# A change to a kernel

A Trainium2 kernel in raw Bass. Each change is traced through the code before it is run; then its result is given, and at the end why.

## The inputs

From the reference program:

~~~python
D_MODEL = 1024
BATCH = 1
SEQ = 1024
DEPTH = 2
N_MIXERS = 3
POOL_WINDOWS = (2, 4, 8, 16)
POOL_GROUPS = len(POOL_WINDOWS)
POOL_GROUP_DIM = D_MODEL // POOL_GROUPS
SGU_CHUNK = 128
SGU_WIDTH = D_MODEL
SGU_HEAD_DIM = 128
SGU_HEADS = SGU_WIDTH // SGU_HEAD_DIM
MLA_HEADS = 16
MLA_Q_LORA = 256
MLA_KV_LORA = 128
MLA_NOPE = 128
MLA_ROPE = 64
MLA_V = 128
ROPE_THETA = 10000.0
Q_BLOCK = 128
D_FF = 4 * D_MODEL
RMS_EPS = 1e-6
LN_EPS = 1e-5
MAX_POS_OFFSET = 4096
N_POOL_LAYERS = len(range(0, DEPTH, N_MIXERS))
N_SGU_LAYERS = len(range(1, DEPTH, N_MIXERS))
N_MLA_LAYERS = len(range(2, DEPTH, N_MIXERS))
DEPTH_2 = 1
GRID_W = 64
HEAD_DIM = 64
D_MIX = D_MODEL
A_HEADS = 8
A_KV_HEADS = 2
B_HEADS = 8
A_WIDTH = A_HEADS * HEAD_DIM
A_KV_WIDTH = A_KV_HEADS * HEAD_DIM
B_WIDTH = B_HEADS * HEAD_DIM
SPLITS = (A_WIDTH, A_KV_WIDTH, A_KV_WIDTH, A_WIDTH, B_WIDTH, B_WIDTH, B_WIDTH, B_WIDTH)
D_IN = sum(SPLITS)
AXIS_DIM = HEAD_DIM // 2
ROPE_PAIRS = AXIS_DIM // 2
def setup_inputs(seed=0):
    out = dict(first_inputs(seed))
    for name, value in second_inputs(seed + 1).items():
        if name != "x":
            out[name + "_2"] = value
    return out
def setup_inputs(seed=0):
    import zlib
    import numpy as np
    out = dict(_drawn_inputs(seed))
    spreads = {}
    factors = {'sgu_ln_g': 4.222,
     'sgu_ln_b': 8.0,
     'sgu_b_s': 2.808,
     'norm_gain_2': 8.0,
     'q_norm_a_2': 8.0,
     'k_norm_a_2': 8.0,
     'na_rpb_2': 35.89,
     'final_norm_gain_2': 7.776}
    for name, (base, spread) in spreads.items():
        noise = np.random.default_rng([zlib.crc32(name.encode()), seed]).standard_normal(out[name].shape)
        drawn = base * np.exp(spread * noise) if base else spread * noise
        out[name] = __import__('jax').numpy.asarray(drawn.astype(out[name].dtype))
    for name, factor in factors.items():
        out[name] = (out[name] * factor).astype(out[name].dtype)
    return out
~~~

## The kernel

This version passes the check below. Parts that the changes do not touch are left out, as marked.

~~~python
import concourse.bass as bass
import numpy as np
from concourse import mybir
F32 = mybir.dt.float32
F32R = mybir.dt.float32r
ALU = mybir.AluOpType
ACT = mybir.ActivationFunctionType
AX_X = mybir.AxisListType.X
P = 128
S = 1024
D = 1024
KT = D // P
NH = 2
H = S // NH
# ... lines 15 to 23 left out
HD = 64
QT = S // P
GRID = 64
# ... lines 27 to 36 left out
PRODUCTS = (("S1", "T1", "D", True), ("A11", "B11", "A", True), ("S2", "T2", "B", True), ("S3", "T3", "C", True),
            ("A12", "B21", "A", False), ("A22", "T4", "C", False), ("S4", "B22", "D", False))
# ... lines 39 to 58 left out
STEPS = ("start opening prepare ahead split weights_lo ada mods norm pool up down values normalise_v spatial gates mix "
         "resplit spill project rotation heads v_a silu plain vals attend_start attend attend_end split_x last_unit last "
         "combine first_up first_tile fetch ops fast fetched_ada fetched_split finish").split()
class Tally:
    def __init__(self):
        self.n = dict.fromkeys("u w c uc un a d t h b q s st n sp ada mod x g o ol r v v2 vg f".split(), 0)
# ... lines 65 to 67 left out
    def __call__(self, name, more=0):
        v = self.n[name] + more
        return self.reg * self.per[name] + v if self.reg is not None and self.per.get(name) else v
# ... lines 71 to 73 left out
    def masked(self, e):
        v = ((self.n["v"] // PAIR - 4) * 2 + e + 1) * MASK_PARTS
        return self.reg * 2 * MASK_PARTS + v if self.reg is not None else v
    def loads(self, n, first=0, ahead=0):
        v = (self.n["v"] // PAIR + 1 + ahead - first) * n
        return self.reg * (self.per["v"] // PAIR * n) + v if self.reg is not None else v
    def fill(self):
        v = self.n["u"] // STAGES + 1
        return self.reg * (self.per["u"] // STAGES) + v if self.reg is not None else v
# ... lines 83 to 91 left out
def reach(eng, sem, count):
    if not isinstance(count, int) or count > 0:
        eng.wait_ge(sem, count)
def build(nc, x_in, cols_in, const_in, ada_w, pool_w, sgu_in, sgu_ws, sgu_bs, sgu_out, w1, w2,
          rope_in, mask_in, w_in2, rpb, w_out2, out):
    top = [(nc.sbuf_base + 31) // 32 * 32]
    def sb(name, shape, dt=F32, at=None):
        size = 4 * int(np.prod(shape[1:]))
        where = top[0] if at is None else at
        if at is None:
# ... lines 102 to 115 left out
    both = sb("both", [P, 4])
# ... lines 117 to 120 left out
    X = sb("X", [P, KT, S])
# ... lines 122 to 167 left out
    PH = sb("PH", [P, 2, PAD + S], at=m_at + 4 * H)
    PS = sb("PS", [P, 2, PAD + S], at=m_at + 4 * H + 8 * (PAD + S))
# ... lines 170 to 177 left out
    QX = nc.dram_tensor("q_heads", (2, 16, HD, S), F32).ap()
    KX = nc.dram_tensor("k_heads", (2, 12, HD, S), F32).ap()
    VX = nc.dram_tensor("v_heads", (12, S, 2, HD), F32).ap()
    NF, NI = 14 * GRID, 9 * GRID
    BX = nc.dram_tensor("position_bias", (8, P, NF + NI), F32).ap()
    OH = sb("OH", [P, SLOTS, H], F32R, at=m_at)
    OL = sb("OL", [P, SLOTS, H], F32R, at=m_at + 4 * SLOTS * H)
    copies = [sb(f"TA{i}", [P, H], at=x_at + at * S) for i, at in enumerate((20, 22, 24, 30, 12))]
    squared = [sb(f"TB{i}", [P, H], at=t_at + at * S) for i, at in enumerate((4, 6, 10, 12))]
# ... lines 187 to 213 left out
    OS = sb("OS", [P, 2, H], at=acc_at + S // 2)
    x_saved = nc.dram_tensor("x_saved", (D, S), F32).ap()
    hidden = nc.dram_tensor("hidden", (F // P, NH, P, 2 * H), F32).ap()
    PS_ALL = nc.alloc_psum_tensor("banks", [P, 8, H], F32)
    A, Dn, B6, B7 = PS_ALL[:, 0:2, :], PS_ALL[:, 2:6, :], PS_ALL[:, 6, :], PS_ALL[:, 7, :]
# ... lines 219 to 225 left out
    def half(hf):
        return slice(hf * H, (hf + 1) * H)
    def value_bank(c, t):
        return PS_ALL[:, ((0, 1, 3, 4, 5, 6, 7, 2), (0, 1, 3, 4, 5, 2, 0, 1))[c][t], :]
    def normed_tile(which, n):
        return X[:, n % KT, half(n // KT)] if which in (1, 3) else NB[:, n % 4, :]
    def up_bank(i):
        return A[:, i % A_BANKS, :]
# ... lines 234 to 242 left out
    def fast_bank(name, g):
        return PS_ALL[:, {"A": 1, "B": 3, "C": 4, "D": (0, 5)[g % 2]}[name], :]
# ... lines 245 to 251 left out
        kk, hf = {"B11": (k, 0), "B21": (KH2 + k, 0), "B22": (KH2 + k, 1), "T4": (k, 1)}[name]
        return Hhi[:, kk, half(hf)], Hlo[:, kk, half(hf)]
    def operand_at(base, q):
        slot, at = (base, q) if q < 4 else (1 - base, q - 4)
# ... lines 256 to 267 left out
    def sum_place(name, k):
        kk, hf = {"T1": (k, 0), "T3": (k, 1), "T2": (KH2 + k, 1), "T4": (KH2 + k, 0)}[name]
        return X[:, kk, half(hf)]
    def sum_shift(l, name, k):
        at = 3 * KT + KH2 + k
        return {"T1": 0.0, "T3": shift_gap[:, k:k + 1], "T2": mod[:, l, at:at + 1], "T4": 0.0}[name]
    def ada_total(l, cc):
        return X[:, 2, :] if (l, cc) in ((0, 5), (1, 0), (1, 1)) else acc[:]
    def stats(hf):
        return (B6, A[:, 1, :])[hf]
# ... lines 278 to 293 left out
    def mod_columns(cc):
        return Dn[:, 0, cc * KT:cc * KT + KT] if cc < 2 else A[:, 0, cc * KT:cc * KT + KT]
# ... lines 296 to 300 left out
            return Whi[:, slot, :], Wlo[:, slot, :]
        return W4hi[:, c - 2, :], W4lo[:, c - 2, :]
    def head_bank(r):
        return PS_ALL[:, (0, 3, 4, 5)[r] if r < 4 else r % A_BANKS, :]
    def chain_steps(r, middle=False):
        if middle:
            return {5: (2,), 6: (4,)}.get(r, ())
        return {0: (), 1: (), 2: (), 3: (0,), 4: (1,), 5: (3,), 6: (5,)}.get(r, (r - 1,))
    def half_of(r):
        return r % 4 // 2 if r < 8 else r - 8
    sem = nc.alloc_semaphore
    cols_loaded, const_loaded = sem("cols_loaded"), sem("const_loaded")
    x_loaded = [sem(f"x_loaded{k}") for k in range(KT)]
    stage_in = [sem(f"stage_filled{i}") for i in range(STAGES)]
    unit_done = sem("unit_done")
    w_hi = sem("weight_hi")
# ... lines 317 to 323 stand in the diff
    std_ready, both_ready, std1_ready = sem("std_ready"), sem("both_ready"), sem("std1_ready")
    x_rescaled = sem("x_rescaled")
    r1_own, r1_ready = sem("r1_own"), sem("r1_ready")
    rstd_own, rstd_ready = sem("rstd_own"), sem("rstd_ready")
    x_sum, x_std, x_rstd = sem("x_sum"), sem("x_std"), sem("x_rstd")
    row_ready, row_copied = sem("row_ready"), sem("row_copied")
    x_paired, x_spread = sem("x_paired"), sem("x_spread")
    own_window, shift_ready = sem("own_window"), sem("shift_ready")
    pooled_g = sem("pooled_scaled")
    pool_w_loaded = sem("pool_w_loaded")
    ada_half, ada_sum, mod_done = sem("ada_half"), sem("ada_sum"), sem("mod_done")
    dve_own, c_ready, set_ready = sem("dve_own"), sem("c_ready"), sem("set_ready")
    gain_ready = sem("gain_ready")
    ws_loaded, ws_masked, bs_ready = sem("ws_loaded"), sem("ws_masked"), sem("bs_ready")
    x_stored, x_back, x_back_first = sem("x_stored"), sem("x_back"), sem("x_back_first")
    x_home = [sem(f"x_home{hf}") for hf in range(NH)]
# ... lines 340 to 354 left out
    rd_done, probs_scaled = sem("rd_done"), sem("probs_scaled")
# ... lines 356 to 358 left out
    o_ready, ot_done, os_done, mixed_done = sem("o_ready"), sem("ot_done"), sem("os_done"), sem("mixed_done")
# ... lines 360 to 369 left out
    def src_in(w, c):
        return w.rearrange("(k p) n -> p k n", p=P)[:, :, bass.ds(c * UC, UC)]
    def src_values(c, kh):
        return sgu_in.rearrange("(k p) n -> p k n", p=P)[:, 4 * kh:4 * kh + 4, D + c * H:D + (c + 1) * H]
    def src_w2(l, c):
        return w2[l].rearrange("(q p) n -> p q n", p=P)[:, bass.ds(c * FT, FT), :]
    def src_ada(l, cc, q):
        return ada_w[l].rearrange("(k p) n -> p k n", p=P)[:, 2 * q:2 * q + 2, bass.ds(cc * D, D)]
    src_pool = pool_w.rearrange("g (k p) n -> p (g k) n", p=P)
    def lagged(u, lag, kind, before):
        w = u - lag
        if w >= 0:
            return [(w, kind)]
        return [(w, before)] if before else []
# ... lines 384 to 386 left out
    def probs_t(x, u, kind, k, m):
        k += neighbourhood(u % QT)[0] // 2 if kind == "B" else 0
        return x[:, (u // 4) % 2, k:k + m, (u % 4) * P:(u % 4 + 1) * P]
    def key_tiles(kind, g):
        return range(KT) if kind == "A" else range(2 * (g % 2), 2 * (g % 2) + 6)
    def piece(n):
        return H if n % H == 0 else n // 2
    def width(kind, u):
        return S if kind == "A" else neighbourhood(u % QT)[1] * GRID
    def nothing(T, *_):
        pass
    def walk(eng, parts):
        do = {**dict.fromkeys(STEPS, nothing), **parts}
        T = Tally()
# ... lines 401 to 406 left out
        def split(src, kind=None):
# ... lines 408 to 417 left out
        def step(kind, nxt, counts, *args):
            if nxt is not None:
# ... lines 420 to 435 left out
        T.add(q=KT)
        do["pool"](T)
        T.add(u=21, ada=8, mod=4, w=2, c=1, b=16, g=1, d=16)
        T.n["un"] = T.n["u"]
        def mlp(l, with_ada, after, then):
# ... lines 441 to 444 left out
            early, late = {}, {}
            if with_ada:
                early = {p: ((0, 5), (1, 0), (1, 1))[(p - 1) // 4] + ((p - 1) % 4,) for p in range(1, 13)}
# ... lines 448 to 450 left out
            for p in range(PAIRS):
                if p in early:
                    stream.append(src_ada(*early[p]))
# ... lines 454 to 490 left out
            for p in range(PAIRS):
                unit = T.n["u"]
                fetch(3)
                if p in early:
                    if p > 1 and early[p][2] == 0:
                        mods(*early[p - 1][:2])
                    ada_ahead(*early[p])
                    fetch(3)
                elif p - 1 in early:
                    mods(*early[p - 1][:2])
# ... lines 501 to 519 left out
        T.add(sp=1)
# ... lines 521 to 523 left out
        T.add(sp=1)
# ... lines 525 to 527 left out
        T.add(a=1)
        split(src_values(1, 0))
        do["values"](T, 0, range(1, 8))
        T.add(a=7)
        split(src_values(1, 1))
        do["values"](T, 1, range(5))
        T.add(a=5)
        split(src_in(sgu_in, 0))
        do["values"](T, 1, range(5, 8))
        T.add(a=3, c=4)
# ... lines 538 to 548 left out
        T.add(h=2 * KT)
# ... lines 550 to 552 left out
        T.add(sp=1)
# ... lines 554 to 556 left out
        T.add(sp=1)
        norm(4)
        ahead = [src_in(w_in2, c) for c in range(1, 13)] + [src_in(w_out2, c) for c in range(4)]
        for T.lead in range(2):
            do["ahead"](T, ahead[T.lead])
        T.lead = 2
        def nxt(j):
            return ahead[j + T.lead]
# ... lines 565 to 567 left out
        T.add(c=-1)
        do["v_a"](T)
        T.add(a=2, c=1)
        step("silu", nxt(3), dict(a=4), 0)
        stores("vals", 0, P, P)
        T.add(d=8, o=8, ol=8)
# ... lines 574 to 583 left out
        do["ahead"](T, nxt(13))
        do["attend_start"](T)
        for kind in "AB":
            def pair(i, first=False, last=False, kind=kind):
                do["attend"](T, kind, i, ("A" if kind == "B" else None) if first else kind, last)
                T.add(v=PAIR, v2=2 * PAIR, vg=4)
            pair(0, first=True)
            T.loop(eng, 2, dict(v=PAIR, v2=2 * PAIR, vg=4), lambda i: pair(i + 1))
            pair(3, last=True)
# ... lines 593 to 599 left out
        do["last"](T)
        count_norm()
        T.add(x=2 * KT, d=16, h=2 * KT)
        do["finish"](T)
    def heads_of(kind, i, e):
        return (2 * i + e, i) if kind == "A" else (2 * i + e + 8, 2 * i + e + 4)
    def load_head(eng, T, kind, i, e, what, ahead=0):
        head, kv = heads_of(kind, i, e)
        if what == "v":
            reach(eng, o_ready, T("vg", 2 * e - 2 + 4 * ahead))
            eng.dma_start(VT[:, e].bitcast(F32), VX[bass.ds(kv, 1)]
                          .rearrange("a (k p) s d -> p (a k) (s d)", p=P)).then_inc(v_loaded[e], 16)
            return
        if what == "bias":
            eng.wait_ge(mask_loaded, 16)
            reach(eng, max_done, T("v", QT * (e - 1) + PAIR * ahead))
            eng.dma_start(bias[e][:], BX[bass.ds(2 * i + e, 1)].rearrange("a p n -> p (a n)")) \
                .then_inc(bias_loaded[e], 16)
            return
        reach(eng, s_ready, T("v", QT * (e - 1) + PAIR * ahead))
        if T.n["v"] == 0 and not ahead:
# ... lines 621 to 623 left out
        if what == "q":
            src = QX[:, bass.ds(head, 1), :, :].rearrange("s h p n -> s (h p) n")
        else:
            src = KX["kh kl".split().index(what), bass.ds(kv, 1), :, :].broadcast_to([2, HD, S])
        for s in range(2):
            eng.dma_start(buffer[s * HD:(s + 1) * HD, e, :].bitcast(F32), src[s]).then_inc(qk_loaded[e], 16)
    def needed(kind):
        return ("q", "kh", "kl", "v") if kind == "A" else ("q", "kh", "kl", "v", "bias")
    block = nc.Block()
    with block:
        @block.sync
        def _(sync):
# ... lines 636 to 642 left out
            def opening(T):
                for k in range(KT):
                    sync.dma_start(X[:, k, :], x_in[k * P:(k + 1) * P, :]).then_inc(x_loaded[k], 16)
# ... lines 646 to 657 left out
            def store_row(k, done):
                sync.wait_ge(d_free, done)
                sync.dma_start(x_saved[k * P:(k + 1) * P, :], X[:, k, :]).then_inc(x_stored, 16)
# ... lines 661 to 675 left out
            def reload_row(k):
                sync.dma_start(X[:, k, :], x_saved[k * P:(k + 1) * P, :]).then_inc(x_again[k], 16)
            def fast(T, l, p, base, unit, last):
# ... lines 679 to 681 left out
                if not last:
# ... lines 683 to 711 left out
            def spill(T):
                for k in range(KT):
                    sync.wait_ge(d_free, T("d", KT + k + 1 - 16))
                    sync.dma_start(x_saved[k * P:(k + 1) * P, :], X[:, k, :]).then_inc(x_stored, 16)
            def spatial(T):
                sync.wait_ge(mod_done, T("mod"))
                sync.dma_start(ws[:], sgu_ws.rearrange("h s t -> s h t")).then_inc(ws_loaded, 16)
                sync.dma_start(bs[:].rearrange("p h t -> p (h t)"),
                               bass.AP(sgu_bs.tensor, 0, [[0, P], [1, KT * P]])).then_inc(ws_loaded, 16)
            def split_x(T, hf):
                sync.wait_ge(x_stored, 16 * KT * T("sp"))
                for n, k in enumerate(LAST_SPLIT):
                    sync.wait_ge(lo_done, T("h", hf * KT + n + 1))
                    sync.dma_start(X[:, k, half(hf)], x_saved[k * P:(k + 1) * P, half(hf)]).then_inc(x_home[hf], 16)
            def project(T, j, gate, first, then=None):
                if first:
                    sync.wait_ge(x_stored, 16 * KT * T("sp"))
                    for k in range(KT):
                        sync.wait_ge(lo_done, T("h", k + 1 - KT))
                        sync.dma_start(X[:, k, :], x_saved[k * P:(k + 1) * P, :]).then_inc(x_back_first if k < FT else x_back, 16)
                for f in range(FT):
                    store_row(FT * j + f, T("d", 3 + f))
            def store(T, i, n_dma, lo, pairs):
                sync.wait_ge(out_hi, T("o", i + 1))
                if lo is not None:
                    sync.wait_ge(out_lo, T("ol", lo + 1))
                for dst, src in pairs:
                    sync.dma_start(dst, src).then_inc(slot_stored[(T.n["o"] + i) % SLOTS], 16)
# ... lines 740 to 742 left out
            def heads(T, what, j, nf):
                for i in range(2 * nf):
                    hf, f = i // nf, i % nf
                    hi, lo = out_slot(T, i)
                    if what == "q":
                        pairs = [(QX[s, 4 * j + 2 * f:4 * j + 2 * f + 2, :, half(hf)].rearrange("h p n -> (h p) n"), t)
                                 for s, t in enumerate((hi, lo))]
                    else:
                        pairs = [(KX[s, 2 * kv + r, :, half(hf)], t[HD * kv:HD * kv + HD])
                                 for s, t in enumerate((hi, lo)) for kv in range(2) for r in range(2)]
                    store(T, i, len(pairs), i, pairs)
            def plain(T, what, head):
                dst = QX if what == "q" else KX
                for i in range(4):
                    hf, f = i // 2, i % 2
                    hi, lo = out_slot(T, i)
                    store(T, i, 2, i, [(dst[s, head + 2 * f:head + 2 * f + 2, :, half(hf)].rearrange("h p n -> (h p) n"),
                                        t) for s, t in enumerate((hi, lo))])
            def vals(T, head, at, n):
                for i in range(QT):
# ... lines 763 to 765 left out
                    for s, t in enumerate((hi, lo)):
# ... lines 767 to 776 left out
            def attend_start(T):
                for e in range(2):
                    for what in ("q", "kh", "kl", "v"):
                        load_head(sync, T, "A", 0, e, what)
# ... lines 781 to 785 left out
            def attend(T, kind, i, before, last):
                following = ("B", 0) if last else (kind, i + 1)
                if before is not None:
# ... lines 789 to 791 left out
                if not (last and kind == "B"):
                    for what in ("q", "kh", "kl", "bias", "v"):
                        if what in needed(following[0]):
                            load_head(sync, T, *following, 0, what, ahead=1)
            def position_bias(h):
                for par in range(2):
                    for row, n, at in ((1 - par, 14, 0), (3 - par, 9, NF)):
                        src = bass.AP(rpb.tensor, (h * 15 + row) * 127 + 63, [[127, n], [-1, GRID], [1, GRID]])
                        dst = BX[h, par * GRID:(par + 1) * GRID, at:at + n * GRID].rearrange("c (r k) -> r c k", k=GRID)
                        sync.dma_start(dst, src).then_inc(bias_built, 16)
# ... lines 802 to 812 left out
            def finish(T):
                for hf in range(NH):
                    for k in range(KT):
                        reach(sync, x_scaled, T("x", KT * hf + k + 1 - 16))
                        sync.dma_start(out[k * P:(k + 1) * P, half(hf)], X[:, k, half(hf)]).then_inc(out_done, 16)
                sync.wait_ge(out_done, 16 * KT * NH)
            walk(sync, dict(start=start, ahead=load, ada=lambda T, l, cc, q: load(T, src_ada(l, cc, q)),
# ... lines 820 to 824 left out
        def _(pool):
# ... lines 826 to 837 left out
            def add_squares(T, order, i):
# ... lines 839 to 843 left out
                if k > 1:
                    last = max(n for n in range(i) if tile(order, n)[0] == hf)
                    pool.wait_ge(sum_done, T("s", adds(order, last)))
# ... lines 847 to 850 left out
            def constant_term():
                pool.wait_ge(const_loaded, 16)
                pool.wait_ge(own_window, 4)
                nc.gpsimd.tensor_tensor(window[:], window[:], con("invc")[:, 15:64:16], ALU.mult).then_inc(own_window, 1)
# ... lines 855 to 858 left out
                nc.gpsimd.tensor_tensor(shift[:].rearrange("p (g d) -> p g d", d=2),
                                        mod[:, 0, 0:KT].rearrange("p (g d) -> p g d", d=2),
                                        window[:].rearrange("p (g d) -> p g d", d=1).broadcast_to([P, 4, 2]),
                                        ALU.mult).then_inc(shift_ready, 1)
# ... lines 863 to 878 left out
            def right_sum(T, l, name, k):
                if name == "T1":
                    pool.wait_ge(lo_done, T("h"))
                    a, b = X[:, k, half(1)], X[:, k, half(0)]
                elif name == "T3":
                    pool.wait_ge(tb_ready, T("b", KH2 + k + 1 - KT))
                    pool.wait_ge(lo_done, T("h", k + 1 - KT))
                    a, b = X[:, KH2 + k, half(1)], X[:, k, half(1)]
                elif name == "T2":
                    pool.wait_ge(lo_done, T("h", KH2 + k + 1 - KT))
                    pool.wait_ge(sums_made, 16 * l + k + 1)
                    a, b = X[:, KH2 + k, half(1)], X[:, k, half(0)]
                else:
                    pool.wait_ge(lo_done, T("h", KH2 + k + 1 - 2 * KT))
                    pool.wait_ge(sums_made, 16 * l + 2 * KH2 + k + 1)
                    a, b = X[:, KH2 + k, half(0)], X[:, KH2 + k, half(1)]
# ... lines 895 to 903 left out
            def last(T):
# ... lines 905 to 912 left out
            def head_cos(r):
                pool.wait_ge(qn_done, r + 1)
                reach(pool, rf_done, r - 1)
                nc.gpsimd.tensor_tensor(COS[:, r % 2, :], QN[:, r % 2, :], rope[:, 0, half(half_of(r))],
                                        ALU.mult).then_inc(cos_done, 1)
            def spatial(T):
                pool.wait_ge(ws_loaded, 32)
                for h in range(KT):
                    nc.gpsimd.tensor_tensor(ws[:, h, :], ws[:, h, :], con("tri"), ALU.mult).then_inc(ws_masked, 1)
            def scale(T, u, kind):
                pool.wait_ge(rd_done, T("v", u + 1))
                pool.sem_inc(sums_seen, 1)
                row = PE_[:, u % 2, 0:width(kind, u)]
                nc.gpsimd.tensor_scalar(out=row, in0=row, scalar1=rden[:, u % 4:u % 4 + 1], scalar2=1.0,
                                        op0=ALU.mult, op1=ALU.mult).then_inc(probs_scaled, 1)
            def mask_bias(T, e, part, ahead=0):
                if part == 0:
                    pool.wait_ge(mask_loaded, 16)
                    pool.wait_ge(bias_loaded[e], T.loads(16, 4, ahead))
                at = slice(part * (NF + NI) // MASK_PARTS, (part + 1) * (NF + NI) // MASK_PARTS)
                nc.gpsimd.tensor_tensor(bias[e][:, at], bias[e][:, at], mask[:, at], ALU.add).then_inc(bias_masked, 1)
            def zero_pad(T, u):
                reach(pool, t_ready, T("v2", 2 * u - 2))
                nc.gpsimd.memset(PE_[:, u % 2, NI:NI + HD], 0.0).then_inc(pad_zeroed, 1)
            def zero_window(T, g):
                reach(pool, o_ready, T("vg", g - 1))
                outside = (((4, 6, 0, 256), (5, 6, 256, 384), (0, 1, 384, 512)),
                           ((2, 4, 256, 512), (7, 8, 0, 128), (2, 3, 128, 256)))[g]
# ... lines 941 to 971 stand in the diff
                pool.wait_ge(mixed_done, T("vg", -3))
                scale(T, -2, "B")
                pool.wait_ge(probs_scaled, T("v", -1))
                gated(T, -3, KT - 1)
                pool.wait_ge(mixed_done, T("vg", -2))
                scale(T, -1, "B")
                pool.wait_ge(probs_scaled, T("v"))
                gated(T, -2, KT - 1)
                gated(T, -1, KT - 1)
            walk(pool, dict(start=start, opening=opening, pool=pool_step, down=down, combine=combine,
                            spatial=spatial, project=project, heads=heads, attend=attend,
                            attend_end=attend_end, last=last))
        @block.scalar
        def _(act):
            def start(T):
                act.wait_ge(cols_loaded, 16)
                nc.scalar.activation(c_act[:], col("c"), ACT.Silu).then_inc(c_ready, 1)
            def split(T, src):
                s = T.n["u"] % STAGES
                act.wait_ge(stage_in[s], T.fill() * 16)
                reach(act, a_ready, T("a"))
                reach(act, d_ready, T("d"))
                reach(act, product_done, 7 * T.n["f"])
                nc.scalar.activation(Whi[:, T.n["w"] % 2, :], stage[:, s, :], ACT.Copy).then_inc(w_hi, 1)
            def square(T, order, i, dual=False, flip=0):
                hf, k = tile(order, i)
# ... lines 998 to 1008 left out
                nc.scalar.activation(SQ[:, i % 2, :], X[:, k ^ flip, half(hf)], ACT.Square).then_inc(sq_done, 1)
# ... lines 1010 to 1033 left out
            def opening(T):
                act.wait_ge(set_ready, 6)
                nc.scalar.activation(root[:], epsc[:, 0:1], ACT.Sqrt)
                for k in range(KT):
# ... lines 1038 to 1040 left out
                    nc.scalar.activation(XSQ[:, k % 4, :], X[:, k, :], ACT.Square).then_inc(sq_done, 1)
# ... lines 1042 to 1086 left out
            def down(T, gate, l, c, then=None):
                if then is not None:
# ... lines 1089 to 1097 left out
            def project(T, j, gate, first, then=None):
                if j == 0 and then is not None:
                    act.wait_ge(set_ready, 6)
                    nc.scalar.activation(root[:], epsc[:, 0:1], ACT.Sqrt)
                if then is not None:
# ... lines 1103 to 1136 left out
            def hidden_hi(T, g, n):
                b = BLOCKS[n][0]
                full = m_full[b][:]
                if b == "11":
                    act.wait_ge(product_done, 7 * g + 5)
                    reach(act, m_lo, 4 * g - 2)
                    source = fast_bank("A", g)
# ... lines 1144 to 1152 left out
            def fast(T, l, p, base, unit, last):
                g = T.n["f"]
                def after(q):
                    act.wait_ge(product_done, 7 * g + q + 1)
                    if not last:
# ... lines 1158 to 1163 left out
                nc.scalar.activation(U1[:], fast_bank("A", g), ACT.Copy).then_inc(first_copied, 1)
# ... lines 1165 to 1169 left out
                if last:
# ... lines 1171 to 1182 left out
            def values(T, c, tokens):
                for n, t in enumerate(tokens):
                    act.wait_ge(a_ready, T("a", n + 1))
                    nc.scalar.activation(V[:, t, half(c)], value_bank(c, t), ACT.Gelu).then_inc(a_free, 1)
            def gates(T, j):
                for hf in range(NH):
                    for f in range(FT):
# ... lines 1190 to 1194 left out
                        nc.scalar.activation(X[:, j * FT + f, half(hf)], A[:, i % 2, :], ACT.Gelu).then_inc(a_free, 1)
# ... lines 1196 to 1210 left out
            def resplit(T):
                act.wait_ge(a_ready, T("a"))
                for hf in range(NH):
                    for k in range(KT):
                        act.wait_ge(d_free, T("d", 4 * (k // 2) + 2 * (k % 2) + hf + 1 - 2 * KT))
                        nc.scalar.activation(Hhi[:, k, half(hf)], X[:, k, half(hf)], ACT.Copy).then_inc(hi_done, 1)
            def upper(hf, ks):
                for k in ks:
                    nc.scalar.activation(Hhi[:, k, half(hf)], X[:, k, half(hf)], ACT.Copy).then_inc(hi_done, 1)
            def split_x(T, hf):
                if hf == 0:
                    act.wait_ge(mixed_done, T("vg", -1))
                    upper(0, LAST_SPLIT[7:])
                else:
                    upper(1, LAST_SPLIT[:7])
                    act.wait_ge(mixed_done, T("vg"))
                    upper(1, LAST_SPLIT[7:])
            def last_unit(T, c):
                act.wait_ge(max_done, T("v"))
                act.wait_ge(o_ready, T("vg"))
                act.wait_ge(stage_in[T.n["u"] % STAGES], T.fill() * 16)
                nc.scalar.activation(last_weights(c)[0], stage[:, T.n["u"] % STAGES, :], ACT.Copy).then_inc(w_hi, 1)
            def last(T):
# ... lines 1234 to 1279 left out
            def v_a(T):
                for hf in range(NH):
                    act.wait_ge(a_ready, T("a", hf + 1))
                    nc.scalar.activation(VF[:, hf, :], A[:, hf, :], ACT.Copy).then_inc(a_free, 1)
# ... lines 1284 to 1291 left out
            def silu(T, j):
                for i in range(4):
# ... lines 1294 to 1297 left out
                    nc.scalar.activation(X[:, j * FT + f, half(hf)], A[:, i % 2, :], ACT.Silu).then_inc(a_free, 1)
# ... lines 1299 to 1302 left out
            def exp(T, u, kind, n):
# ... lines 1304 to 1306 left out
                if kind == "B":
                    scores = SC[:, u % 2, 0:n]
                nc.scalar.activation(PE_[:, u % 2, 0:n], scores, ACT.Exp, bias=neg_max[:, u % 4:u % 4 + 1],
                                     scale=-1.0 if kind == "B" else 1.0,
                                     accum_out=den[:, u % 4:u % 4 + 1]).then_inc(exp_done, 1)
            def probs_hi(T, u, kind):
                for g, first, m in banks(width(kind, u)):
                    act.wait_ge(t_ready, T("v2", 2 * u + g + 1))
                    if u % 4 == 0:
                        reach(act, o_ready, T("vg", u // 4 - 1))
                    nc.scalar.activation(probs_t(PTh, u, kind, first, m), TP[:, g, 0:m * P]
                                         .rearrange("p (k q) -> p k q", q=P), ACT.Copy).then_inc(th_done, 1)
            def lower_half(T, g):
                act.wait_ge(o_ready, T("vg", g + 1))
                reach(act, os_done, T("vg", g - 1))
                nc.scalar.activation(OT[0:HD, g % 2, :], OB[HD:P, g % 2, :], ACT.Copy).then_inc(ot_done, 1)
            def attend(T, kind, i, before, last):
                for u in range(PAIR):
                    for w, k in lagged(u, 8, kind, before):
                        if w % 4 == 3:
                            lower_half(T, w // 4)
                    for w, k in lagged(u, 3, kind, before):
                        probs_hi(T, w, k)
                    for w, k in lagged(u, 1, kind, before):
                        exp(T, w, k, width(k, w))
            def attend_end(T):
                probs_hi(T, -3, "B")
                exp(T, -1, "B", width("B", -1))
                probs_hi(T, -2, "B")
                act.wait_ge(mixed_done, T("vg", -4))
                upper(0, LAST_SPLIT[:2])
                probs_hi(T, -1, "B")
                lower_half(T, -2)
                upper(0, LAST_SPLIT[2:5])
                act.wait_ge(o_ready, T("vg"))
                upper(0, LAST_SPLIT[5:7])
                lower_half(T, -1)
            walk(act, dict(start=start, prepare=prepare, v_a=v_a, split=split, fetched_split=split, opening=opening,
# ... lines 1345 to 1347 left out
                           split_x=split_x, last_unit=last_unit, last=last, vals=vals, silu=silu, plain=plain, attend=attend, attend_end=attend_end))
        @block.vector
        def _(dve):
# ... lines 1351 to 1357 left out
            def ada(T, l, cc, q, into=None):
                s = T.n["u"] % STAGES
                total = ada_total(l, cc) if into is None else into[:]
                if q == 0 and (l, cc) == (1, 2):
                    dve.wait_ge(m_stored["12"], 16 * T.n["f"])
                if q == 0 and into is None:
# ... lines 1364 to 1366 left out
                if q == 0:
                    nc.vector.tensor_scalar(out=total, in0=stage[:, s, 0:D], scalar1=c_act[:, 0:1], scalar2=None,
                                            op0=ALU.mult).then_inc(ada_half, 1)
                else:
                    nc.vector.scalar_tensor_tensor(out=total, in0=stage[:, s, 0:D], scalar=c_act[:, 2 * q:2 * q + 1],
                                                   in1=total, op0=ALU.mult, op1=ALU.add).then_inc(ada_half, 1)
                dve.wait_ge(ada_half, T("ada", 1))
                nc.vector.scalar_tensor_tensor(out=total, in0=stage[:, s, D:2 * D],
                                               scalar=c_act[:, 2 * q + 1:2 * q + 2], in1=total, op0=ALU.mult,
                                               op1=ALU.add).then_inc(unit_done, 1)
            def mods(T, l, cc):
# ... lines 1378 to 1380 left out
                nc.vector.tensor_tensor(mod[:, l, bass.ds(cc * KT, KT)], sums_of,
                                        cols[:, bass.ds(cc * KT + b, KT)], ALU.add).then_inc(mod_done, 1)
# ... lines 1383 to 1392 left out
            def make_gain(T, which):
                if which == 4:
                    nc.vector.tensor_scalar(out=g_sq[:, :, 0], in0=col("final_g"), scalar1=0.0, scalar2=1.0,
                                            op0=ALU.mult, op1=ALU.add).then_inc(g_sq_ready, 1)
                    nc.vector.tensor_tensor(g_sq[:, :, 1], col("final_g"), col("final_g"),
                                            ALU.mult).then_inc(g_sq_ready, 1)
                    nc.vector.tensor_tensor(gain[:, 4, :], col("final_g"), col("gain2"), ALU.mult).then_inc(gain_ready, 1)
# ... lines 1400 to 1402 left out
                nc.vector.scalar_tensor_tensor(out=gain[:, which, :], in0=mod[:, l, sc:sc + KT], scalar=1.0,
                                               in1=col(("mix_g", "mlp_g")[which % 2] + str(l)), op0=ALU.add,
                                               op1=ALU.mult).then_inc(gain_ready, 1)
            def invert(T, hf, dual=False):
                if dual:
# ... lines 1408 to 1410 left out
                    nc.vector.tensor_scalar(out=both[:], in0=pair_of(hf, 0), scalar1=EPS, scalar2=None,
                                            op0=ALU.mult).then_inc(dve_own, 1)
# ... lines 1413 to 1424 left out
            def normed(n):
                k = pooled_tile(n)
                for hf, bank in enumerate((B7, B6)):
# ... lines 1428 to 1430 left out
                    nc.vector.scalar_tensor_tensor(out=PH[:, n % 2, PAD + hf * H:PAD + (hf + 1) * H],
                                                   in0=X[:, k, half(hf)], scalar=0.5 if k < 2 else 1.0, in1=bank,
                                                   op0=ALU.mult, op1=ALU.mult).then_inc(tb_ready, 1)
# ... lines 1434 to 1439 left out
            def pooled(n):
                k = pooled_tile(n)
                group, last, reach_back = k // 2, PH[:, n % 2, :], 1
                dve.wait_ge(set_ready, 6)
                dve.wait_ge(tb_ready, 2 * n + 2)
                for j in range(group + 1):
                    chained(nc.vector.tensor_tensor(PS[:, j % 2, PAD:], last[:, PAD:],
                                                    last[:, PAD - reach_back:PAD + S - reach_back], ALU.add))
                    last, reach_back = PS[:, j % 2, :], 2 * reach_back
                chained(nc.vector.scalar_tensor_tensor(out=PO[:, k, :], in0=last[:, PAD:],
                                                       scalar=1.0 / WINDOWS[group], in1=PH[:, n % 2, PAD:],
                                                       op0=ALU.mult, op1=ALU.subtract))
                chained(nc.vector.tensor_tensor(PF[:], last[:, PAD:PAD + 16],
                                                con("invc")[:, group * 16:(group + 1) * 16], ALU.mult))
# ... lines 1454 to 1461 left out
            def pool(T):
# ... lines 1463 to 1479 left out
                chained(nc.vector.tensor_tensor(pg[:], mod[:, 0, 2 * KT:3 * KT], col("pool_scale"), ALU.mult))
# ... lines 1481 to 1496 left out
            def add_pooled(j):
                for i in range(4 * j, 4 * j + 4):
                    hf, k = i % 4 // 2, KT - 2 - 2 * j + i % 2
                    dve.wait_ge(d_ready, i + 1)
                    nc.vector.scalar_tensor_tensor(out=X[:, k, half(hf)], in0=pooled_bank(i),
                                                   scalar=pg[:, k:k + 1], in1=X[:, k, half(hf)],
                                                   op0=ALU.mult, op1=ALU.add).then_inc(d_free, 1)
# ... lines 1504 to 1507 left out
            def norm_scaled(T, which, n):
# ... lines 1509 to 1516 left out
                nc.vector.scalar_tensor_tensor(out=normed_tile(which, n), in0=X[:, k, half(hf)],
                                               scalar=gain[:, which, k:k + 1], in1=(B7, Dn[:, 0, :])[hf],
                                               op0=ALU.mult, op1=ALU.mult).then_inc(tb_ready, 1)
# ... lines 1520 to 1568 left out
            def weight_sum(T, g, name, free):
                s = T.n["u"] % STAGES
                if name == "S1":
                    dve.wait_ge(stage_in[s], T.fill() * 16)
                    if free is not None:
# ... lines 1574 to 1605 left out
            def fast(T, l, p, base, unit, last):
                g = T.n["f"]
                def after(q):
                    if not last:
# ... lines 1610 to 1614 left out
                if not last:
# ... lines 1616 to 1622 left out
                join(g, 0, U2[:], 2, "B", U1[:])
# ... lines 1624 to 1631 left out
                if last:
# ... lines 1633 to 1643 left out
                if last:
                    hidden_lo(g, 3)
            def add_to_x(T, gate, then, split_at, l, c):
                for i in range(2 * KT):
                    hf, k = down_tile(c, i)
                    if i in split_at:
                        part = split_at.index(i)
                        weights_lo(T, T.n["u"] - 1, T.n["w"] - 1, part, part + 1)
# ... lines 1652 to 1656 left out
                    nc.vector.scalar_tensor_tensor(out=X[:, k, half(hf)], in0=Dn[:, i % D_BANKS, :],
                                                   scalar=gate[:, k:k + 1], in1=X[:, k, half(hf)],
                                                   op0=ALU.mult, op1=ALU.add).then_inc(d_free, 1)
                    if then is not None:
# ... lines 1661 to 1663 left out
            def values(T, c, tokens):
                for n, t in enumerate(tokens):
                    dve.wait_ge(a_free, T("a", n + 1))
                    nc.vector.bn_stats(bstat[:, t, c, :], V[:, t, half(c)]).then_inc(bs_own, 1)
            def offsets():
                dve.wait_ge(ws_loaded, 32)
                dve.wait_ge(row_sum, 1)
                for h in range(KT):
                    bank = (B6, B7)[h // 4]
                    nc.vector.scalar_tensor_tensor(out=bs[:, h, :], in0=bank[:, h % 4 * P:(h % 4 + 1) * P],
                                                   scalar=col("ln_b")[:, h:h + 1], in1=bs[:, h, :],
                                                   op0=ALU.mult, op1=ALU.add).then_inc(bs_ready, 1)
            def normalise_v(T):
# ... lines 1677 to 1683 left out
                for i in range(KT):
                    ins = nc.vector.tensor_scalar(out=V[:, i, :], in0=V[:, i, :], scalar1=mv[:, i, 0:1],
                                                  scalar2=vrs[:, i:i + 1], op0=ALU.subtract, op1=ALU.mult)
# ... lines 1687 to 1695 left out
            def mix(T, j):
                for h in range(2):
                    head = 2 * j + h
                    for hf in range(NH):
# ... lines 1700 to 1708 left out
                        nc.vector.tensor_tensor(X[:, head, half(hf)], bank, X[:, head, half(hf)],
                                                ALU.mult).then_inc(d_free, 1)
# ... lines 1711 to 1738 left out
            def last(T):
                for i in range(2 * KT):
                    hf, k = i // KT, i % KT
                    if i % 2 == 0:
                        dve.wait_ge(x_home[hf], 16 * KT)
                        dve.wait_ge(r1_ready, hf + 1)
                        for m in (k, k + 1):
                            nc.vector.scalar_tensor_tensor(out=X[:, m, half(hf)], in0=X[:, m, half(hf)],
                                                           scalar=col("final_g")[:, m:m + 1], in1=A[:, hf, :],
                                                           op0=ALU.mult, op1=ALU.mult).then_inc(x_rescaled, 1)
# ... lines 1749 to 1760 left out
            def scaled(T, n):
# ... lines 1762 to 1764 left out
                nc.vector.scalar_tensor_tensor(out=X[:, k, half(hf)], in0=X[:, k, half(hf)],
                                               scalar=col("final2")[:, k:k + 1], in1=(B7, Dn[:, 0, :])[hf],
                                               op0=ALU.mult, op1=ALU.mult).then_inc(x_scaled, 1)
            def project(T, j, gate, first, then=None):
# ... lines 1769 to 1772 left out
                for i in range(4):
                    hf, k = i // 2, FT * j + i % 2
                    dve.wait_ge(d_ready, T("d", i + 1))
                    nc.vector.scalar_tensor_tensor(out=X[:, k, half(hf)], in0=Dn[:, i, :], scalar=gate[:, k:k + 1],
                                                   in1=X[:, k, half(hf)], op0=ALU.mult, op1=ALU.add).then_inc(d_free, 1)
# ... lines 1778 to 1806 left out
            def head_norm(r):
                if r >= 0:
# ... lines 1809 to 1813 left out
                    nc.vector.scalar_tensor_tensor(out=QN[:, r % 2, :], in0=copies[r % len(copies)][:], scalar=g,
                                                   in1=B6, op0=ALU.mult, op1=ALU.mult).then_inc(qn_done, 1)
# ... lines 1816 to 1877 left out
            def whole_output(T, g):
                e = g // 2 % 2
                part = slice(e * HD, (e + 1) * HD)
                dve.wait_ge(ot_done, T("vg", g + 1))
                reach(dve, mixed_done, T("vg", g - 1))
                nc.vector.tensor_tensor(OS[part, g % 2, :], OB[0:HD, g % 2, :], OT[0:HD, g % 2, :],
                                        ALU.add).then_inc(os_done, 1)
# ... lines 1885 to 1915 left out
        def _(pe):
# ... lines 1917 to 2219 left out
            def last(T):
                for i in range(2 * KT):
# ... lines 2222 to 2225 left out
                    if i == 0:
                        pe.wait_ge(r1_own, 1)
                        for hf in range(NH):
                            along_columns(A[:, hf, :], std1[:, hf, :]).then_inc(r1_ready, 1)
                    if i == 2:
                        reach(pe, std_ready, T("n"))
                    if i == 9:
                        pe.wait_ge(os_done, T("vg"))
# ... lines 2234 to 2359 left out
            def turn(T, u, kind, zeroed=0):
                pe.wait_ge(probs_scaled, T("v", u + 1))
# ... lines 2362 to 2439 left out
    both = np.concatenate([full.reshape(P, -1), inner.reshape(P, -1)], axis=1)
# ... lines 2441 to 2445 left out
    two = lambda v: np.concatenate([v.reshape(-1), v.reshape(-1)])
# ... lines 2447 to 2474 left out
~~~

## The check

Each version is built for the chip and then run in the instruction-level simulator with its race detector on. The run must end, and the outputs must be finite and agree with the reference within bounds. A version can fail by a data race, a semaphore race, a deadlock, NaN or inf, wrong values, a read of memory that it has not written, or a refusal by the build. The simulator fills memory that was never written with NaN and refuses most reads of bytes that still belong to an earlier tile.

## Change 1, to the kernel above

~~~diff
--- before.py
+++ after.py
@@ -317,7 +317,7 @@
     a_ready, a_free = sem("a_ready"), sem("a_free")
     d_ready, d_free = sem("d_ready"), sem("d_free")
     tb_ready = sem("tb_ready")
-    ta_ready = sem("ta_ready")
+    half_gated = sem("half_gated")
     hi_done, lo_done = sem("hi_done"), sem("lo_done")
     sq_done, sum_done, stat_done = sem("square_done"), sem("sum_done"), sem("stat_done")
     g_sq_ready = sem("g_sq_ready")
@@ -941,31 +941,39 @@
                 for x in (PTh, PTl):
                     for k0, k1, q0, q1 in outside:
                         nc.gpsimd.memset(x[:, g, k0:k1, q0:q1].bitcast(F32), 0.0).then_inc(window_zeroed, 1)
-            def gated(T, g, tile):
+            def gated(T, g, tile, piece=None):
                 e = g // 2 % 2
                 part, hf = slice(e * HD, (e + 1) * HD), g % 2
-                reach(pool, mixed_done, T("vg", g))
-                pool.wait_ge(os_done, T("vg", g + 1))
-                dst = X[part, bass.ds(tile, 1), half(hf)].rearrange("p a n -> p (a n)")
-                nc.gpsimd.tensor_tensor(dst, OS[part, g % 2, :], dst, ALU.mult).then_inc(mixed_done, 1)
+                if piece == 1:
+                    pool.wait_ge(half_gated, T("vg", g + 1))
+                else:
+                    reach(pool, mixed_done, T("vg", g))
+                    pool.wait_ge(os_done, T("vg", g + 1))
+                a, b = (0, H) if piece is None else (piece * H // 2, (piece + 1) * H // 2)
+                dst = X[part, bass.ds(tile, 1), hf * H + a:hf * H + b].rearrange("p a n -> p (a n)")
+                nc.gpsimd.tensor_tensor(dst, OS[part, g % 2, a:b], dst, ALU.mult)                     .then_inc(half_gated if piece == 0 else mixed_done, 1)
             def attend(T, kind, i, before, last):
                 for u in range(PAIR):
                     if u % 4 == 1:
-                        reach(pool, mixed_done, T("vg", (u - 9) // 4))
+                        reach(pool, half_gated, T("vg", (u - 9) // 4))
+                    if u % 4 == 2:
+                        reach(pool, mixed_done, T("vg", (u - 10) // 4))
                     for w, k in lagged(u, 2, kind, before):
                         scale(T, w, k)
-                    if kind == "B" and before == "A" and u < 2:
-                        zero_pad(T, u)
-                    if kind == "B" and before == "A" and u in (5, 9):
+                    if kind == "B" and before == "A" and u in (2, 3):
+                        zero_pad(T, u - 2)
+                    if kind == "B" and before == "A" and u in (6, 10):
                         zero_window(T, u // 4 - 1)
-                    if kind == "B" and u in (5, 6, 7):
-                        mask_bias(T, 1, u - 5)
-                    if (kind == "B") != last and u in (13, 14, 15):
-                        mask_bias(T, 0, u - 13, ahead=1)
-                    for w, k in lagged(u, 9, kind, before):
-                        if w % 4 == 3:
-                            pool.wait_ge(probs_scaled, T("v", u - 1))
-                            gated(T, w // 4, tile_of(kind, i, w < 0))
+                    for part, at in enumerate((6, 7, 7) if before == "A" else (3, 6, 7)):
+                        if kind == "B" and u == at:
+                            mask_bias(T, 1, part)
+                    if (kind == "B") != last and u in (11, 14, 15):
+                        mask_bias(T, 0, max(u - 13, 0), ahead=1)
+                    for piece in range(2):
+                        for w, k in lagged(u, 9 + piece, kind, before):
+                            if w % 4 == 3:
+                                pool.wait_ge(probs_scaled, T("v", u - 1))
+                                gated(T, w // 4, tile_of(kind, i, w < 0), piece)
             def tile_of(kind, i, previous):
                 return i + (4 if kind == "B" else 0) - (1 if previous else 0)
             def attend_end(T):
~~~

### Trace

**Step 1. The hunks.**
- Semaphore line: `ta_ready` goes and `half_gated` is allocated.
- `gated`: takes `piece`. Pieces 0 and 1 cover columns 0:256 and 256:512 of `OS[part, g % 2]` and of the X half. Piece 0 increments `half_gated`, anything else `mixed_done`.
- `attend` on the pool queue, waits: `half_gated` at u%4==1, `mixed_done` at u%4==2.
- `zero_pad` moves from u=0,1 to u=2,3, and `zero_window` from u=5,9 to u=6,10.
- `mask_bias` for e=1 moves from 5,6,7 to (6,7,7) or (3,6,7). For e=0 it moves from 13,14,15 to 11,14,15.
- `gated` is called at lag 9 (piece 0) and lag 10 (piece 1).

**Step 2. Names.** Is `ta_ready` still read somewhere? No printed line uses it, but many lines are left out, so this stays a small risk. `piece` shadows the outer `piece(n)` only inside pool `gated` and `attend`, and neither calls that function. `if piece is None` gives (0, H), so `attend_end` keeps its full width.

**Step 3. Which groups meet which trips.** With PAIR=16, lag 9 gives w=-9,-5,-1,3 at u=0,4,8,12, so g=-3,-2,-1,0. Lag 10 gives the same w at u=1,5,9,13. Both pieces of a group therefore fall in one `attend`, with the same `tile_of(kind, i, w < 0)`. For g=-3 at the first B pair the tile is 0+4-1=3 in both; for g=0 it is i+4 in both. In the first A pair `before` is None, so only u=12 and u=13 act.

**Step 4. Counts of `half_gated`.** Piece 0 of group g raises it to vg+g+1.
- u=1 waits for vg + (-8)//4 = vg-2, and g=-3 at u=0 gives vg-2.
- u=5 waits for vg-1, from g=-2.
- u=9 waits for vg, from g=-1.
- u=13 waits for vg+1, from g=0.

In the first pair (vg=0) the first three are skipped by `reach`, and u=13 waits for 1, raised at u=12. Every target is raised by an earlier instruction of the same queue, so none of them hangs.

**Step 5. Counts of `mixed_done`.** Piece 1 at u=1 raises it to vg-2, and u=2 waits for vg + (-8)//4 = vg-2. At u=14 the wait is vg+1, raised at u=13. `gated(T, -3, KT-1)` in `attend_end` waits for vg-3, which is g=0 of the last pair, finished at u=13. Then full pieces raise vg-2, vg-1 and vg, which ACT's `split_x` expects. `half_gated` stops three short, and no printed line waits on it afterwards.

**Step 6. Does `mixed_done` still cover the first half?** Piece 1 has no `os_done` wait, but it waits `half_gated >= vg+g+1`, raised by piece 0 of the same group after `os_done`. A reader that sees `mixed_done` has both halves behind it. Piece 0 of g+1 waits `mixed_done >= vg+g+1`, so increments of different groups cannot mix. X and OS are on the same partitions, 256 fp32 columns, both SBUF: legal for GpSimd.

**Step 7. OS reuse and the later release.** `whole_output(g)` waits for vg+g-1, hence group g-2, the previous owner of slot g%2. Could the later release close a cycle? ACT's `lower_half(g)` runs at trip 4g+11, and DVE's `whole_output(g)` waits for its `ot_done`. Group g-2's piece 1 is on pool trip 4g+5, whose `scale` needs unit 4g+3 only. That unit is well behind the units DVE must have handled by then. No cycle.

**Step 8. `zero_pad`.** Unit 0's pad is now written at u=2, after `scale(0)`. Before, it came ahead of that scale. Could the transpose read an unwritten pad through `probs_scaled` alone? The memset raises its own `pad_zeroed`, and `turn` has a `zeroed` argument; the lines that use it are left out. The memset waits t_ready >= v2-2, that is unit -2 transposed out of slot 0, which needs `scale(-2)` from u=0. Unit 1 waits for v2, unit -1, scaled at u=1. Both terminate. Columns 576:640 do not meet the B rows of at most 576 that `exp` and `scale` write, and the A-wide scales of units -2 and -1 are ordered by `t_ready`.

**Step 9. `zero_window`.** g=0 at u=6 waits o_ready >= vg-1, group -2. g=1 at u=10 waits for vg, group -1. ACT's `lower_half` at lag 8 waits for group -1's output on trip 7, and PE needs nothing from pool trip 10 for that output. The consumer for group 0 comes after unit 3's transpose, and pool reaches u=6 on scales of units up to 4. No hang; the memsets keep their own `window_zeroed`.

**Step 10. `mask_bias` for e=1 at u=3.** It waits for `bias_loaded[1]` of this pair, whose load waits max_done >= v: all units of the previous pair. Those need nothing from pool trip 3 on. The question is the sync queue. Its e=1 loads stand in lines left out. If `v` stood before `bias`, the load would sit behind o_ready >= vg, group -1's output. PE might reach that only after turning unit 3, which pool scales at u=5, and this would be a cycle. The printed ahead loop has the order `"q", "kh", "kl", "bias", "v"`, with `bias` first; the e=1 order is not printed. The loads printed before it wait on the previous pair's output of group 1, long finished. At the first B pair part 0 is at u=6, later than before.

**Step 11. Counts of `bias_masked`.** In trips 6,7,7 parts 0,1,2 each occur once; in 3,6,7 also. All are out by u=7, as before, ahead of unit 8. For e=0, u=11 gives max(-2,0)=0, then 1 and 2. Its load waits max_done >= v+8 and, earlier on sync, o_ready >= vg for the e=1 `v`. ACT needs that output at trip 7, and pool at u=11 has scaled up to unit 9. In the last A pair n["v"]=48, so `loads` gives (3+1+1-4)*16=16, right for the first bias load. The load itself protects bias[0] from reads of units 0 to 7. Cumulative targets keep their order, e=1 before the next e=0.

**Step 12. `probs_scaled` wait.** At trip u the last scale is unit u-2, so the count is v+u-1, exactly `T("v", u - 1)`. At u=1 it is v, at u=13 v+12. Both are reached by own earlier instructions.

**Step 13. Weighing.** No printed line gives a fault. The riskiest new access is piece 1 reading OS with no direct `os_done` wait, closed by `pool.wait_ge(half_gated, T("vg", g + 1))`. What remains is the unseen sync order for e=1 at u=3, a possible hidden use of `ta_ready`, and the pad wait in `turn`. The forecast is a pass.

Verdict before the run: it passes the check (chance of passing: 83 in 100).

### Result

The version passed the check. It also gave the right result on a Trainium2 chip.

## Why change 1 passed

A near version failed with a data race:

~~~text
RaceCondition: Serialization hazard (Pool instruction with Q7 core 4 reading SBUF partitions 64-79 then Pool instruction with Q7 core 0 reading SBUF partitions 64-79): the earlier instruction is Pool instruction #129 and engine Pool is only synchronized with Pool instructions through #127 when the current instruction issues; two Q7 cores both reading, or both writing, the same 16 SBUF partitions at the same time can corrupt data and hang the Pool engine (seen on trn2 hardware). Make the Pool engine wait for the earlier instruction's completion before it issues the current one.
Earlier instruction:
[cut]
~~~

From that version to this one (the hunks that bear on the fault; one other is left out):

~~~diff
--- before.py
+++ after.py
@@ -945,22 +945,27 @@
                 e = g // 2 % 2
                 part, hf = slice(e * HD, (e + 1) * HD), g % 2
-                if piece != 1:
+                if piece == 1:
+                    pool.wait_ge(half_gated, T("vg", g + 1))
+                else:
+                    reach(pool, mixed_done, T("vg", g))
                     pool.wait_ge(os_done, T("vg", g + 1))
                 a, b = (0, H) if piece is None else (piece * H // 2, (piece + 1) * H // 2)
                 dst = X[part, bass.ds(tile, 1), hf * H + a:hf * H + b].rearrange("p a n -> p (a n)")
-                ins = nc.gpsimd.tensor_tensor(dst, OS[part, g % 2, a:b], dst, ALU.mult)
-                if piece != 0:
-                    ins.then_inc(mixed_done, 1)
+                nc.gpsimd.tensor_tensor(dst, OS[part, g % 2, a:b], dst, ALU.mult)                     .then_inc(half_gated if piece == 0 else mixed_done, 1)
             def attend(T, kind, i, before, last):
                 for u in range(PAIR):
+                    if u % 4 == 1:
+                        reach(pool, half_gated, T("vg", (u - 9) // 4))
+                    if u % 4 == 2:
+                        reach(pool, mixed_done, T("vg", (u - 10) // 4))
                     for w, k in lagged(u, 2, kind, before):
                         scale(T, w, k)
-                    if kind == "B" and before == "A" and u < 2:
-                        zero_pad(T, u)
-                    if kind == "B" and before == "A" and u in (5, 9):
+                    if kind == "B" and before == "A" and u in (2, 3):
+                        zero_pad(T, u - 2)
+                    if kind == "B" and before == "A" and u in (6, 10):
                         zero_window(T, u // 4 - 1)
-                    early = 5 if before == "A" else 3
-                    if kind == "B" and u in (early, 6, 7):
-                        mask_bias(T, 1, max(u - 5, 0))
+                    for part, at in enumerate((6, 7, 7) if before == "A" else (3, 6, 7)):
+                        if kind == "B" and u == at:
+                            mask_bias(T, 1, part)
                     if (kind == "B") != last and u in (11, 14, 15):
                         mask_bias(T, 0, max(u - 13, 0), ahead=1)
@@ -968,11 +973,16 @@
                         for w, k in lagged(u, 9 + piece, kind, before):
                             if w % 4 == 3:
+                                pool.wait_ge(probs_scaled, T("v", u - 1))
                                 gated(T, w // 4, tile_of(kind, i, w < 0), piece)
             def tile_of(kind, i, previous):
                 return i + (4 if kind == "B" else 0) - (1 if previous else 0)
             def attend_end(T):
+                pool.wait_ge(mixed_done, T("vg", -3))
                 scale(T, -2, "B")
+                pool.wait_ge(probs_scaled, T("v", -1))
                 gated(T, -3, KT - 1)
+                pool.wait_ge(mixed_done, T("vg", -2))
                 scale(T, -1, "B")
+                pool.wait_ge(probs_scaled, T("v"))
                 gated(T, -2, KT - 1)
                 gated(T, -1, KT - 1)
~~~

The weak point is the Pool queue. `scale`, `mask_bias` and the memsets start at partition 0, so core 4 works on partitions 64-79. `gated` for e=1 starts at `e * HD` = 64, so core 0 works there. The rule comes from the message: Pool must wait for the earlier instruction before issuing one in which another core also reads, or also writes, those partitions.

Groups -2 and -1 have e=1; their pieces run at u=4, 5 and u=8, 9. `pool.wait_ge(probs_scaled, T("v", u - 1))` waits for `scale` of unit u-2, the last full-width instruction ahead of each piece. That holds only because part 0 of `mask_bias` left u=5 (for 6 in the first B pair, for 3 in the others) and `zero_window` left u=5 and 9 for 6 and 10; at 5 or 9 they would stand between that scale and the piece. In the other direction, the `half_gated` wait at u=5, 9 and the `mixed_done` wait at u=6, 10 precede the next scale.

The near version lacks these waits, and its piece 0 increments nothing. Its message has core 4 first (#129), then core 0, with Pool synchronized only through #127. That is a full-width instruction followed by an e=1 `gated`, likely a `scale`. The missing `probs_scaled` wait matches this order.

The trace in hindsight. The forecast was right, but the trace never raised the deciding hazard. Steps 4, 5 and 12 counted the waits correctly, yet treated them only as possible deadlocks.

One sentence of step 13 is false: "The riskiest new access is piece 1 reading OS". The riskiest pair is a full-width Pool instruction beside an e=1 `gated` (cores 4 and 0 on partitions 64-79), closed by the `probs_scaled` wait and the new `half_gated`/`mixed_done` waits. Steps 9 to 11 moved the memsets and masks without asking which of them stood before an e=1 piece.

Steps 2, 8 and 10 rested on left-out lines. The pass settles a hidden `ta_ready` use, the pad order and the sync order for this run.

To carry over. When Pool work on a partition slice that does not start at 0 is split or moved among full-width Pool instructions, list the Pool neighbours on both sides of each piece and find the completion wait between each pair whose cores meet on the same 16 partitions.
